# A change to a kernel

A Trainium2 kernel in Tile. Each change is traced through the code before it is run; then its result is given, and at the end why.

## The inputs

From the reference program:

~~~python
D_MODEL = 1024
BATCH = 1
SEQ = 1024
DEPTH = 2
GRID_W = 64
CTX_LEN = 256
W_CONV = D_MODEL
W_LRU = D_MODEL
W_EVEN = W_CONV + W_LRU
N_LRU_HEADS = 8
LRU_HEAD_DIM = W_LRU // N_LRU_HEADS
CONV_WIDTH = 31
CONV_PAD = (15, 15)
SHORT_CONV_WIDTH = 4
SHORT_CONV_PAD = (2, 1)
LRU_C = 8.0
W_POOL = 2 * D_MODEL
POOL_WINDOWS = (2, 4, 8, 16)
N_POOL_GROUPS = len(POOL_WINDOWS)
POOL_GROUP_DIM = W_POOL // N_POOL_GROUPS
N_EVEN = (DEPTH + 1) // 2
N_ODD = DEPTH // 2
RMS_EPS = 1e-6
LN_EPS = 1e-5
kernel_name = "hybrid_conv_rglru_pool_prefix_dit"
_drawn_inputs = setup_inputs
def setup_inputs(seed: int = 0) -> dict:
    key = jax.random.key(seed)
    ks = jax.random.split(key, 32)
    f32 = jnp.float32
    def nrm(k, shape, s):
        return s * jax.random.normal(k, shape, f32)
    ua = jax.random.uniform(ks[20], (N_EVEN, 2, W_LRU), f32, 0.9, 0.999)
    pa = ua ** (1.0 / LRU_C)
    lam = jnp.log(pa) - jnp.log1p(-pa)
    return {
        "x": nrm(ks[0], (BATCH, SEQ, D_MODEL), 1.0),
        "c": nrm(ks[1], (BATCH, D_MODEL), 1.0),
        "ctx": nrm(ks[2], (BATCH, CTX_LEN, D_MODEL), 1.0),
        "c_ctx": nrm(ks[3], (D_MODEL,), 1.0),
        "norm_g": 1.0 + nrm(ks[4], (DEPTH, D_MODEL), 0.1),
        "mod_w": nrm(ks[5], (DEPTH, D_MODEL, 3 * D_MODEL), 0.5 * D_MODEL ** -0.5),
        "mod_b": nrm(ks[6], (DEPTH, 3 * D_MODEL), 0.02),
        "ev_w_in": nrm(ks[7], (N_EVEN, D_MODEL, 3 * W_CONV + 2 * W_LRU), D_MODEL ** -0.5),
        "ev_conv_w": nrm(ks[8], (N_EVEN, CONV_WIDTH, W_CONV), CONV_WIDTH ** -0.5),
        "ev_conv_b": nrm(ks[9], (N_EVEN, W_CONV), 0.02),
        "ev_ln_g": 1.0 + nrm(ks[10], (N_EVEN, W_CONV), 0.1),
        "ev_ln_b": nrm(ks[11], (N_EVEN, W_CONV), 0.02),
        "ev_sconv_w": nrm(ks[12], (N_EVEN, SHORT_CONV_WIDTH, W_LRU), SHORT_CONV_WIDTH ** -0.5),
        "ev_sconv_b": nrm(ks[13], (N_EVEN, W_LRU), 0.02),
        "ev_w_r": nrm(ks[14], (N_EVEN, 2, N_LRU_HEADS, LRU_HEAD_DIM, LRU_HEAD_DIM), LRU_HEAD_DIM ** -0.5),
        "ev_b_r": nrm(ks[15], (N_EVEN, 2, W_LRU), 0.02),
        "ev_w_i": nrm(ks[16], (N_EVEN, 2, N_LRU_HEADS, LRU_HEAD_DIM, LRU_HEAD_DIM), LRU_HEAD_DIM ** -0.5),
        "ev_b_i": nrm(ks[17], (N_EVEN, 2, W_LRU), 0.02),
        "ev_lam": lam,
        "ev_w_out": nrm(ks[18], (N_EVEN, W_EVEN, D_MODEL), W_EVEN ** -0.5),
        "od_w_in": nrm(ks[21], (N_ODD, D_MODEL, 2 * W_POOL), D_MODEL ** -0.5),
        "od_w_grp": nrm(ks[22], (N_ODD, N_POOL_GROUPS, POOL_GROUP_DIM, POOL_GROUP_DIM), POOL_GROUP_DIM ** -0.5),
        "od_scale": 1.0 + nrm(ks[23], (N_ODD, W_POOL), 0.1),
        "od_w_out": nrm(ks[24], (N_ODD, W_POOL, D_MODEL), W_POOL ** -0.5),
        "final_g": 1.0 + nrm(ks[25], (D_MODEL,), 0.1),
    }
def setup_inputs(seed=0):
    import zlib
    import numpy as np
    out = dict(_drawn_inputs(seed))
    spreads = {}
    factors = {'ctx': 9.584,
     'ev_conv_b': 8.0,
     'ev_ln_g': 6.256,
     'ev_ln_b': 32.485,
     'ev_b_r': 51.438,
     'ev_b_i': 25.016,
     'od_scale': 3.492}
    for name, (base, spread) in spreads.items():
        noise = np.random.default_rng([zlib.crc32(name.encode()), seed]).standard_normal(out[name].shape)
        drawn = base * np.exp(spread * noise) if base else spread * noise
        out[name] = __import__('jax').numpy.asarray(drawn.astype(out[name].dtype))
    for name, factor in factors.items():
        out[name] = (out[name] * factor).astype(out[name].dtype)
    return out
~~~

## The kernel

This version passes the check below. Parts that the changes do not touch are left out, as marked.

~~~python
from contextlib import ExitStack
import numpy as np
import concourse.bass as bass
import concourse.tile as tile
from concourse import mybir
from concourse._compat import with_exitstack
F32 = mybir.dt.float32
F32R = mybir.dt.float32r
AF = mybir.ActivationFunctionType
ALU = mybir.AluOpType
PSUM = bass.MemoryType.PSUM
P = 128
S = 1024
C = 256
E = C + S
D = 1024
KT = D // P
H = 512
HALF = (slice(0, H), slice(H, S))
ROW = 64
GROUPS = (1, 3, 2, 0)
WINDOWS = tuple(2 << g for g in GROUPS)
PADW = 8
PW = ROW + 2 * PADW
NR = H // ROW
O_CONVW = 0
O_CONVB = O_CONVW + KT * 31
O_LNG = O_CONVB + KT
O_L4 = O_LNG + KT
O_SCW = O_L4 + KT
O_SCB = O_SCW + KT * 4
O_BR = O_SCB + KT
O_BI = O_BR + 2 * KT
O_LAM = O_BI + 2 * KT
O_NG = O_LAM + 2 * KT
O_MB = O_NG + 2 * KT
O_OS = O_MB + 2 * 3 * KT
O_FG = O_OS + 2 * KT
N_SM = O_FG + KT
KD = 6
KR = KT - KD
KW = 4 // ((KR + 1) // 2)
BOPS = ("b11", "t1", "t2", "b21", "t3", "b22", "t4")
@with_exitstack
def body(ctx, tc, xT, ctxT, cc, ccol, modT, modW, win, gw, wout, wu, grp, wg, wo1, small, edge, ident, outT):
    nc = tc.nc
    mult, add, sub = ALU.mult, ALU.add, ALU.subtract
    base = ctx.enter_context(tc.tile_pool(name="base", bufs=1))
    dpool = ctx.enter_context(tc.tile_pool(name="dpool", bufs=16))
    xpool = ctx.enter_context(tc.tile_pool(name="xpool", bufs=KT))
    wpool = ctx.enter_context(tc.tile_pool(name="wpool", bufs=2))
    tpool = ctx.enter_context(tc.tile_pool(name="tpool", bufs=4))
    apool = ctx.enter_context(tc.tile_pool(name="apool", bufs=2))
    pm = ctx.enter_context(tc.tile_pool(name="pm", bufs=4, space=PSUM))
    pc = ctx.enter_context(tc.tile_pool(name="pc", bufs=1, space=PSUM))
    dram = ctx.enter_context(tc.tile_pool(name="dram", bufs=1, space=bass.MemoryType.DRAM))
    wfold = [dram.tile([4, P, KT, P], F32, tag=f"wfold{g}", name=f"wfold{g}") for g in range(4)]
    yb_raw = [dram.tile([P, S], F32, tag=f"yb_raw{j}", name=f"yb_raw{j}") for j in range(KT)]
    y_raw = [{n: dram.tile([P, 2 * S], F32, tag=f"y_{n}_{p}", name=f"y_{n}_{p}") for n in BOPS} for p in range(2)]
    x1_part = [dram.tile([P, S], F32, tag=f"x1_part{j}", name=f"x1_part{j}") for j in range(KT)]
    def dtile(name, dt=F32):
        return dpool.tile([P, S], dt, tag="d", name=name)
    def xtile(name, dt=F32):
        return xpool.tile([P, S], dt, tag="x", name=name)
    def ttile(name):
        return tpool.tile([P, H], F32, tag="t", name=name)
    def atile(name):
        return apool.tile([P, NR * PW], F32, tag="acc", name=name)
    def psum(name):
        return pm.tile([P, H], F32, tag="mm", name=name)
    def wide(name):
        return pc.tile([P, S], F32, tag="xb", name=name)
    def banks(name, n):
        if n % 2:
            t = wide(name)
            return [t[:, h] for h in HALF]
        return [pc.tile([P, H], F32, tag=f"c{i}", name=f"{name}_{i}") for i in range(2)]
    def split(src, hi, lo, eng):
        return (nc.scalar.copy(hi, src),
                eng.tensor_tensor(out=lo, in0=src, in1=hi.bitcast(F32), op=sub))
    chain = [None]
    def load(out, src):
        with ExitStack() as lctx:
            if chain[0] is not None:
                lctx.enter_context(tc.issue_after(chain[0].ins))
            d = nc.sync.dma_start(out, src)
            if chain[0] is not None:
                chain[0] = d
    def wload(src, name, eng, n=D, out=None):
        raw = wpool.tile([P, n], F32, tag="wr", name=f"wr_{name}")
        load(raw, src)
        if out is None:
            hi = wpool.tile([P, n], F32R, tag="wh", name=f"wh_{name}")
            lo = wpool.tile([P, n], F32R, tag="wl", name=f"wl_{name}")
        else:
            hi, lo = out(f"wh_{name}", F32R), out(f"wl_{name}", F32R)
        split(raw, hi, lo, eng)
        return hi, lo
    def mm3_steps(ps, w, xs, cols, ks=KT):
        hi, lo = w
        xh, xl = xs
        for k in range(ks):
            kc = slice(k * P, (k + 1) * P)
            nc.tensor.matmul(ps, hi[:, kc], xh[k][:, cols], start=(k == 0), stop=False)
            nc.tensor.matmul(ps, hi[:, kc], xl[k][:, cols], start=False, stop=False)
            nc.tensor.matmul(ps, lo[:, kc], xh[k][:, cols], start=False, stop=(k == ks - 1))
            yield
    def mm3(ps, w, xs, cols, ks=KT):
        for _ in mm3_steps(ps, w, xs, cols, ks):
            pass
    sm = base.tile([P, N_SM], F32, name="sm")
    eg = base.tile([P, 4 * 16], F32, name="eg")
    def col(o, n=1):
        return sm[:, o : o + n]
    ones = base.tile([P, P], F32, name="ones")
    nc.vector.memset(ones, 1.0 / D)
    eps_r = base.tile([P, 1], F32, name="eps_r")
    nc.vector.memset(eps_r, 1e-6)
    eps_l = base.tile([P, 1], F32, name="eps_l")
    nc.vector.memset(eps_l, 1e-5)
    tiny = base.tile([P, 1], F32, name="tiny")
    nc.vector.memset(tiny, 1e-34)
    NL = 2 * KT
    lam = col(O_LAM, NL)
    chalf = base.tile([P, NL], F32, name="chalf")
    cneg = base.tile([P, NL], F32, name="cneg")
    sa = base.tile([P, NL], F32, name="sa")
    sb = base.tile([P, NL], F32, name="sb")
    sz = base.tile([P, NL], F32, name="sz")
# ... lines 130 to 145 left out
    def rstd(acc, eps, name, wn=0):
        n = acc.shape[-1]
        ps = psum(f"ms_{name}") if n < H else banks(f"ms_{name}", wn)[0]
        nc.tensor.matmul(ps[:, :n], ones, acc, start=True, stop=True)
        rt = ttile(f"sq_{name}")
        nc.scalar.activation(rt[:, :n], ps[:, :n], AF.Sqrt, bias=eps)
        nc.vector.reciprocal(acc, rt[:, :n])
    def rstd_cols(acc, name, idD, rpool, wn):
# ... lines 154 to 156 left out
        r = rpool.tile([P, H // P], F32, tag="rc", name=f"rc_{name}")[:, :nt]
# ... lines 158 to 160 left out
        nc.vector.reciprocal(r, r)
        t = ttile(f"dg_{name}")[:, :n]
        nc.vector.tensor_tensor(out=t.rearrange("p (c t) -> p c t", t=P),
                                in0=idD.unsqueeze(1).to_broadcast([P, nt, P]),
# ... lines 165 to 167 left out
    m0 = base.tile([P, 2, 3 * KT], F32, name="m0")
    a0 = base.tile([P, 2, KT], F32, name="a0")
    m1 = base.tile([P, 1, 3 * KT], F32, name="m1")
    a1 = base.tile([P, 1, KT], F32, name="a1")
    def mod_tile(t, l, m, raw, vecs, junk):
        for i, vec in enumerate(vecs):
            nc.vector.scalar_tensor_tensor(out=junk, in0=raw, scalar=1.0, in1=vec,
                                           op0=mult, op1=mult, accum_out=t[:, i, m : m + 1])
        n = len(vecs)
        v = t[:, :n, m]
        nc.vector.tensor_tensor(out=v, in0=v, in1=col(O_MB + l * 3 * KT + m).to_broadcast([P, n]), op=add)
    def mod_scale(t, a, l, k):
        n = t.shape[1]
        nc.vector.scalar_tensor_tensor(out=a[:, :, k], in0=t[:, :, KT + k], scalar=1.0,
                                       in1=col(O_NG + l * KT + k).to_broadcast([P, n]), op0=add, op1=mult)
    def load_c(i, t, part=slice(0, D)):
        nc.sync.dma_start(t, cc[i, part].partition_broadcast(P))
        nc.scalar.activation(t, t, AF.Silu)
    def fold(g, raw_tile, out_tile, g_tile=None, w_tile=None):
        g_tile = g_tile or dtile
        gh, gl = [], []
        for i in range(2):
# ... lines 190 to 197 left out
        if w_tile is not None:
            ws = [wload(wu[g, kp], f"wu_{g}_{kp}", nc.gpsimd, out=w_tile[kp]) for kp in range(KT // 2)]
            yield
        for kp in range(KT // 2):
            wh, wl = wload(wu[g, kp], f"wu_{g}_{kp}", nc.gpsimd) if w_tile is None else ws[kp]
            for s in range(2):
                ps = psum(f"fold_{g}_{kp}_{s}")
# ... lines 205 to 215 left out
    def fold_split(g, out_tile, raws, g_high, g_low, w_tile, half_tile):
        gs = []
        for i in range(2):
            hi, lo = g_high[i](f"gh_{g}_{i}", F32R), g_low[i](f"gl_{g}_{i}", F32R)
            load(raws[i], grp[g, i])
            split(raws[i], hi, lo, nc.gpsimd)
            gs += [(hi[:, h], lo[:, h]) for h in HALF]
        yield
        for kp in range(KT // 2):
# ... lines 225 to 227 left out
            for n in range(2):
                hi, lo = half_tile(f"wh_{g}_{kp}_{n}"), half_tile(f"wl_{g}_{kp}_{n}")
                split(raw[:, HALF[n]], hi, lo, nc.gpsimd)
                for s in range(2):
                    ps = pss[s]
# ... lines 233 to 260 left out
                dst = wfold[g][:, :, 2 * kp : 2 * kp + 2, :]
                o = out_tile(f"fo_{g}_{kp}_{s}")
                nc.scalar.copy(o, ps)
                nc.sync.dma_start(dst[:, :, s, :].rearrange("m p c -> p m c"),
                                  o.rearrange("p (m c) -> p m c", c=P))
            yield
    EVAC = 1000
    cpool = tc.alloc_tile_pool(name="cpool", bufs=1)
    cth = [cpool.tile([P, D], F32R, name=f"cth{i}") for i in range(2)]
    ctl = [cpool.tile([P, D], F32R, name=f"ctl{i}") for i in range(2)]
    cL = cpool.tile([P, D], F32, name="cL")
    hh, hl, ch, cl = [], [], [], []
    with ExitStack() as sctx:
        fpool = sctx.enter_context(tc.tile_pool(name="fpool", bufs=6))
        gpool = sctx.enter_context(tc.tile_pool(name="gpool", bufs=5))
        spool = sctx.enter_context(tc.tile_pool(name="spool", bufs=1))
        def fo_tile(name):
            return fpool.tile([P, H], F32, tag="fo", name=name)
        def g_tile(name, dt=F32):
            return gpool.tile([P, D], dt, tag="g", name=name)
        def g_high(name, dt):
            return wpool.tile([P, D], dt, tag="wh", name=name)
        def half_tile(name):
            return tpool.tile([P, H], F32R, tag="t", name=name)
        tags = iter(("wr", "wl", "wh", "wr", "wr", "wl", "wl", "wr"))
        def raw_tile(name, dt=F32):
            return wpool.tile([P, D], dt, tag=next(tags), name=name)
        def both_folds():
            yield from fold_whole(0, fo_tile, g_tile, raw_tile)
            yield from fold_split(1, fo_tile, cx, (g_tile, g_tile), (g_tile, g_high), raw_tile, half_tile)
        folds = both_folds()
        def fold_some(n):
            for _ in range(n):
                next(folds, None)
        cC = spool.tile([P, D], F32, name="cC")
        cx = [spool.tile([P, D], F32, name=f"cx_{i}") for i in range(2)]
        xs = []
        acc = [atile("ssq0"), atile("ssq1")]
        accc = spool.tile([P, C], F32, name="ssqc")
        def sumsq(acc_, v, n, first, name, eng, tile_=ttile):
            if first:
                nc.scalar.activation(acc_[:, :n], v, AF.Square)
            else:
                q = tile_(name)
                nc.scalar.activation(q[:, :n], v, AF.Square)
                eng.tensor_tensor(out=acc_[:, :n], in0=acc_[:, :n], in1=q[:, :n], op=add)
        junk = spool.tile([P, D], F32, name="junk")
        def modulation(k, between=lambda: None):
            raws_ = []
            for m in (k, KT + k):
                raws_.append(dtile(f"mod0_{m}"))
                load(raws_[-1], modT[0, m])
            between()
            for m, raw in zip((k, KT + k), raws_):
                mod_tile(m0, 0, m, raw, (cL, cC), junk)
            mod_scale(m0, a0, 0, k)
        idx = spool.tile([P, P], F32, name="idx")
        ccv = spool.tile([P, KT, 2], F32, name="ccv")
        def mod_row(j):
            ps = psum(f"modr_{j}")[:2, : KR * P]
            for q in range(KT // KW):
                raw = dtile(f"modw_{j}_{q}")
                load(raw[:, : KW * KR * P], modW[j, q])
                for e in range(KW):
                    k = KW * q + e
                    nc.tensor.matmul(ps, ccv[:, k], raw[:, e * KR * P : (e + 1) * KR * P],
                                     start=(k == 0), stop=(k == KT - 1))
            row = ttile(f"modrow_{j}")[:2, : KR * P]
            nc.scalar.copy(row, ps)
            pst = psum(f"modt_{j}")[:, : 2 * KR].rearrange("p (m c) -> p c m", c=2)
            for e in range(KR):
                nc.tensor.matmul(pst[:, :, e], row[:, e * P : (e + 1) * P], idx[:2, :2], start=True, stop=True)
            ms = slice(j * KT + KD, (j + 1) * KT)
            nc.vector.scalar_tensor_tensor(out=m0[:, :, ms], in0=pst, scalar=1.0 / D,
                                           in1=col(O_MB + ms.start, KR).unsqueeze(1).to_broadcast([P, 2, KR]),
                                           op0=mult, op1=add)
        def modulate(k):
            t = xs[k]
            shift = m0[:, 0, k : k + 1]
            for h in range(2):
                nc.vector.scalar_tensor_tensor(out=t[:, HALF[h]], in0=t[:, HALF[h]], scalar=a0[:, 0, k : k + 1],
                                               in1=rx[h], op0=mult, op1=mult)
            th, tl = dtile(f"h0h_{k}", F32R), dtile(f"h0l_{k}", F32R)
            nc.scalar.activation(th, t, AF.Identity, bias=shift)
            nc.vector.scalar_tensor_tensor(out=tl, in0=t, scalar=shift, in1=th.bitcast(F32), op0=add, op1=sub)
            hh.append(th)
            hl.append(tl)
        def modulate_ctx(k):
            i, q4 = k // 4, k % 4
            cs = slice(q4 * C, (q4 + 1) * C)
            nc.vector.tensor_scalar(out=cx[i][:, cs], in0=cx[i][:, cs], scalar1=a0[:, 1, k : k + 1],
                                    scalar2=m0[:, 1, k : k + 1], op0=mult, op1=add)
            ch.append(cth[i][:, cs])
            cl.append(ctl[i][:, cs])
            if q4 == 3:
                cast_ = split(cx[i], cth[i], ctl[i], nc.vector)[0]
            return cast_ if q4 == 3 else None
        def x_load(k):
            t = xtile(f"x_{k}")
            load(t, xT[k])
            xs.append(t)
            for h in range(2):
                sumsq(acc[h], t[:, HALF[h]], H, k == 0, f"xsq_{k}_{h}", nc.vector if h else nc.gpsimd)
        for i in range(2):
            chain[0] = nc.sync.dma_start(cx[i][:1], cc[i : i + 1])
        for i, t in enumerate((cL, cC)):
            ps = banks(f"c_{i}", i)
            for h in range(2):
                nc.tensor.matmul(ps[h], ones[:1], cx[i][:1, HALF[h]], start=True, stop=True)
            for h in range(2):
                nc.scalar.activation(t[:, HALF[h]], ps[h], AF.Silu, scale=float(D))
        def ctx_load(i):
            load(cx[i].rearrange("p (k n) -> p k n", n=C), ctxT[4 * i : 4 * i + 4].rearrange("k p n -> p k n"))
            for q4 in range(4):
                sumsq(accc, cx[i][:, q4 * C : (q4 + 1) * C], C, i + q4 == 0, f"csq_{i}_{q4}", nc.gpsimd, fo_tile)
        def ctx_scale():
            rstd(accc, eps_r, "c")
            for i in range(2):
                v = cx[i].rearrange("p (k n) -> p k n", n=C)
                nc.vector.tensor_tensor(out=v, in0=v, in1=accc.unsqueeze(1).to_broadcast([P, 4, C]), op=mult)
        def ctx_split(i):
            for k in range(4 * i, 4 * i + 4):
                c = modulate_ctx(k)
            return c
        def first_weights():
            fold_some(1)
            load(sm, small)
        fold_some(1)
        modulation(0, first_weights)
        x_load(0)
        x_load(1)
        x_load(2)
        x_load(3)
        fold_some(2)
        x_load(4)
        x_load(5)
        x_load(6)
        modulation(1)
        x_load(7)
        load(ccv, ccol)
        nc.scalar.activation(ccv, ccv, AF.Silu)
        load(idx, ident)
        modulation(2)
        rx = [rstd_cols(acc[h][:, :H], f"x{h}", idx, spool, h) for h in range(2)]
        mod_row(1)
        mod_row(0)
        fold_some(2)
        for k in range(KD, KT):
            mod_scale(m0, a0, 0, k)
        modulation(4)
        fold_some(1)
        modulate(0)
        modulation(3)
        modulation(5)
# ... lines 415 to 425 left out
        ctx_scale()
        wxb = wload(win[3 * KT], "xb0", nc.gpsimd)
        wvg = wload(win[KT], "vg0", nc.gpsimd)
        ctx_split(0)
        with tc.issue_after(ctx_split(1).ins):
            decay_rates()
        chain[0] = None
    last = {}
    def on(eng, f, *args, **kw):
        with ExitStack() as octx:
            if eng in last:
                octx.enter_context(tc.issue_after(last[eng].ins))
            last[eng] = f(*args, **kw)
        return last[eng]
    def act(*args, **kw):
        return on("act", nc.scalar.activation, *args, **kw)
    def cast(dst, src):
        return on("act", nc.scalar.copy, dst, src)
    def gp(*args, **kw):
        return on("pool", nc.gpsimd.tensor_tensor, *args, **kw)
    def mm3_fixed(ps, w, xs, cols):
        hi, lo = w
        xh, xl = xs
        for k in range(KT):
            kc = slice(k * P, (k + 1) * P)
            on("pe", nc.tensor.matmul, ps, hi[:, kc], xh[k][:, cols], start=(k == 0), stop=False)
            on("pe", nc.tensor.matmul, ps, hi[:, kc], xl[k][:, cols], start=False, stop=False)
            on("pe", nc.tensor.matmul, ps, lo[:, kc], xh[k][:, cols], start=False, stop=(k == KT - 1))
            yield
    def all_of(steps):
        for _ in steps:
            pass
    def raw_load(src, name):
        raw = wpool.tile([P, D], F32, tag="wr", name=f"wr_{name}")
        nc.sync.dma_start(raw, src)
        return raw
    def raw_split(raw, name):
        hi = wpool.tile([P, D], F32R, tag="wh", name=f"wh_{name}")
        lo = wpool.tile([P, D], F32R, tag="wl", name=f"wl_{name}")
        cast(hi, raw)
        gp(out=lo, in0=raw, in1=hi.bitcast(F32), op=sub)
        return hi, lo
    us = []
    NT = 15
    wsum = base.tile([P, KT, NT], F32, name="wsum")
    taps = col(O_CONVW, KT * 31).rearrange("p (j k) -> p j k", k=31)
    nc.vector.tensor_tensor(out=wsum, in0=taps[:, :, 0 : 2 * NT : 2], in1=taps[:, :, 1 : 2 * NT : 2], op=add)
    edges = base.tile([P, KT], F32, name="edges")
    edge_junk = base.tile([P, 8], F32, name="edge_junk")
    lnacc = [atile("lnsum0"), atile("lnsum1")]
    fixed = [True]
    def vec(f, **kw):
        return on("vec", f, **kw) if fixed[0] else f(**kw)
    def tap(acc_, src, w, o, dst=None):
        a, b = max(0, -o), H - max(0, o)
        vec(nc.vector.scalar_tensor_tensor, out=(acc_ if dst is None else dst)[:, a:b], in0=src[:, a + o : b + o],
            scalar=w, in1=acc_[:, a:b], op0=mult, op1=add)
        if dst is not None:
            vec(nc.vector.tensor_copy, out=dst[:, b:], in_=acc_[:, b:])
    def conv(j):
        acc_, late = banks(f"conv{j}", 0)
        ue, uo = us[j][:, 0::2], us[j][:, 1::2]
        ub = uo if j >= NSPREAD else both_sum(j)
        bias, edge_ = col(O_CONVB + j), edges[:, j : j + 1]
        w = lambda k: col(O_CONVW + 31 * j + k)
        both = lambda n: wsum[:, j, n : n + 1] if n < NT else w(30)
        vec(nc.vector.tensor_scalar, out=acc_, in0=ue, scalar1=w(15), scalar2=None, op0=mult)
        yield
        vec(nc.vector.tensor_scalar, out=late, in0=uo, scalar1=w(16), scalar2=None, op0=mult)
        yield
        for n in range(NT + 1):
            if n < NT - 1 and n != 7:
                tap(acc_, ue, w(2 * n + 1), n - 7)
                yield
            if n != 8:
                tap(late, uo, w(2 * n), n - 8)
                yield
        if ub is uo:
            edge_sum(j)
            vec(nc.vector.tensor_tensor, out=uo, in0=uo, in1=ue, op=add)
            yield
        tap(acc_, ue, w(2 * NT - 1), NT - 1 - 7, ue)
        yield
        vec(nc.vector.scalar_tensor_tensor, out=acc_, in0=ub, scalar=both(7), in1=ue, op0=mult, op1=sub)
        yield
        vec(nc.vector.scalar_tensor_tensor, out=ue, in0=ue, scalar=bias, in1=late, op0=add, op1=add)
# ... lines 512 to 516 left out
        for i, n in enumerate([n for n in range(NT) if n not in (7, 8)]):
            tap((acc_, late)[i % 2], ub, both(n), n - 7)
            yield
        tap(acc_, ub, both(NT), NT - 7, uo)
        yield
        vec(nc.vector.scalar_tensor_tensor, out=uo, in0=uo, scalar=bias, in1=late, op0=add, op1=add)
# ... lines 523 to 525 left out
    NSPREAD = 5
    def vadd(**kw):
        return vec(nc.vector.tensor_tensor, **kw)
    def ln_sums(by=vadd):
        for j in range(summed[0], ended[0]):
            for h in range(2):
                first = us[0][:, HALF[h]] if j == 1 else lnacc[h][:, :H]
                by(out=lnacc[h][:, :H], in0=first, in1=us[j][:, HALF[h]], op=add)
        summed[0] = max(summed[0], ended[0])
    def edge_sum(j):
        vec(nc.vector.scalar_tensor_tensor, out=edge_junk, in0=us[j][:, 1::2][:, H - 8 :], scalar=-1.0,
            in1=taps[:, j, 0:16:2], op0=mult, op1=mult, accum_out=edges[:, j : j + 1])
    def spread_sum():
        j = spread_[0]
        edge_sum(j)
        vec(nc.vector.tensor_tensor, out=cL[:, HALF[j % 2]], in0=us[j][:, 1::2], in1=us[j][:, 0::2], op=add)
        spread_[0] += 1
    def both_sum(j):
        while spread_[0] <= j:
            spread_sum()
        return cL[:, HALF[j % 2]]
    def at_rest():
        while spread_[0] < min(whole_[0], ended[0] + 2, NSPREAD):
            spread_sum()
    going, begun, whole_ = [iter(())], [0], [0]
    def fill(n):
        while n > 0:
            try:
                next(going[0])
                n -= 1
            except StopIteration:
                if begun[0] >= whole_[0]:
                    return
                going[0] = conv(begun[0])
                begun[0] += 1
    with ExitStack() as actx:
        upool = actx.enter_context(tc.tile_pool(name="upool", bufs=4, reuse_waits="tile"))
        lpool = actx.enter_context(tc.tile_pool(name="lpool", bufs=1))
        L = [lpool.tile([P, E], F32, tag=f"l{i}", name=f"l{i}") for i in range(6)]
        def utile(name, dt=F32):
            return upool.tile([P, E], dt, tag="u", name=name)
        def first_tap(j, src, dst):
            act(dst, src, AF.Identity, bias=col(O_SCB + j), scale=col(O_SCW + 4 * j + 2))
        def other_taps(j, src, dst, between=0):
            n = src.shape[-1]
            for k, o in ((0, -2), (1, -1), (3, 1)):
                a, b = max(0, -o), n - max(0, o)
                vec(nc.vector.scalar_tensor_tensor, out=dst[:, a:b], in0=src[:, a + o : b + o],
                    scalar=col(O_SCW + 4 * j + k), in1=dst[:, a:b], op0=mult, op1=add)
                fill(between)
        def rec_tanh(st):
            j, uc, gates, roots = st
            for d in range(2):
                act(roots[d], gates[2 * d], AF.Tanh, scale=chalf[:, d * KT + j : d * KT + j + 1])
        def rec_exp(st):
            j, uc, gates, roots = st
            for d in range(2):
                act(gates[2 * d], gates[2 * d], AF.Exp, scale=cneg[:, d * KT + j : d * KT + j + 1])
        def rec_root(st):
            for d in range(2):
                act(st[3][d], st[3][d], AF.Sqrt, bias=tiny)
        def rec_input(st, d):
            iu = st[2][2 * d + 1]
            gp(out=iu, in0=iu, in1=st[1], op=mult)
        def rec_scaled(st, d):
            iu = st[2][2 * d + 1]
            gp(out=iu, in0=iu, in1=st[3][d], op=mult)
        def rec_scan(st, d):
            at, iu = st[2][2 * d : 2 * d + 2]
            vec(nc.vector.scalar_tensor_tensor, out=iu, in0=at, scalar=1.0, in1=iu, op0=add, op1=mult)
            if d == 0:
                ctx_, lat = slice(0, C), slice(C, E)
                first = iu[:, C - 1 : C]
            else:
                ctx_, lat = slice(C - 1, None, -1), slice(E - 1, C - 1, -1)
                first = iu[:, 0:1]
            vec(nc.vector.tensor_tensor_scan, out=iu[:, ctx_], data0=at[:, ctx_], data1=iu[:, ctx_],
                initial=0.0, op0=mult, op1=add)
            vec(nc.vector.tensor_tensor_scan, out=iu[:, lat], data0=at[:, lat], data1=iu[:, lat],
                initial=first, op0=mult, op1=add)
        def rec_sum(st, by):
            hs, hb = st[2][1], st[2][3]
            by(out=hs[:, C:], in0=hs[:, C:], in1=hb[:, C:], op=add)
            nc.sync.dma_start(yb_raw[st[0]], hs[:, C:])
# ... lines 610 to 637 left out
        for j in range(KT):
# ... lines 639 to 648 left out
            wva = raw_split(raw_load(win[j], f"va{j}"), f"va{j}")
            sg = [ttile(f"sg{j}_{h}") for h in range(2)]
            act(sg[0], vg[0], AF.Sigmoid)
            all_of(mm3_fixed(vg[1], w, (hh, hl), HALF[1]))
# ... lines 653 to 659 left out
            gwh, gwl = [tpool.tile([P, H], F32R, tag="t", name=f"w{n}_gw{j}") for n in "hl"]
            raw = wpool.tile([P, H], F32, tag="wr", name=f"wr_gw{j}")
# ... lines 662 to 723 left out
        def gb_weights(j):
            src, name = ((win[4 * KT + j], f"gb{j}") if j < KT else
                         (wout[j - KT, 1], f"wob{j - KT}") if j < 2 * KT else
                         (win[2 * KT + (0, KT // 2)[j - 2 * KT]], f"ga{(0, KT // 2)[j - 2 * KT]}"))
            gws[j] = raw_split(raw_load(src, name), name)
        def gb_product(j, w):
            if j == 4:
                gps[j] = (lambda t: [t[:, h] for h in HALF])(wide(f"gb{j}"))
            else:
                gps[j] = [psum(f"gb{j}_{h}") for h in range(2)]
            for h in range(2):
                all_of(mm3_fixed(gps[j][h], w, (hh, hl), HALF[h]))
        sbs = {}
        def gb_silu(j):
            sbs[j] = [ttile(f"sb{j}_{h}") for h in range(2)]
            for h in range(2):
                act(sbs[j][h], gps[j][h], AF.Silu)
# ... lines 741 to 757 left out
        hi = wpool.tile([P, D], F32R, tag="wh", name="wh_gb4")
        lo = wpool.tile([P, D], F32R, tag="wl", name="wl_gb4")
# ... lines 760 to 767 left out
    vpool = ctx.enter_context(tc.tile_pool(name="vpool", bufs=2, reuse_waits="tile"))
    d2pool = ctx.enter_context(tc.tile_pool(name="d2pool", bufs=16, reuse_waits="tile"))
    def d2tile(name, dt=F32):
        return d2pool.tile([P, S], dt, tag="d2", name=name)
    hpool = ctx.enter_context(tc.tile_pool(name="hpool", bufs=1))
    m1p = hpool.tile([P, 2 * KT, 2], F32, name="m1p")
    cH = hpool.tile([P, H], F32, name="cH")
    def vtile(name):
        return vpool.tile([P, H], F32, tag="v", name=name)
    KH = KT // 2
    def operand(ops, name, alloc, x):
        hi = [alloc(f"{x}_{name}h{i}", F32R) for i in range(2)]
        lo = [alloc(f"{x}_{name}l{i}", F32R) for i in range(2)]
        halves = lambda ts: [t[:, h] for t in ts for h in HALF]
        ops[name] = halves(hi), halves(lo)
    def split_op(ops, name, i, src):
        hi, lo = ops[name]
        return split(src, hi[i], lo[i], nc.vector)
    def block_sums(b11, b12, b21, b22, t3, eng):
        eng.tensor_tensor(out=t3, in0=b22, in1=b12, op=sub)
        eng.tensor_tensor(out=b12, in0=b12, in1=b11, op=sub)
        eng.tensor_tensor(out=b11, in0=b22, in1=b12, op=sub)
        eng.tensor_tensor(out=b21, in0=b21, in1=b11, op=sub)
        return dict(t2=b11, t1=b12, t3=t3, t4=b21, b22=b22)
    loaded = [None]
    def wquad_begin(src, name, ring):
        raw = []
        for i in range(2):
            r = wpool.tile([P, D], F32, tag="wr", name=f"wr_{name}_{i}")
# ... lines 797 to 800 left out
        def op(v, i):
            t = ring(f"wq_{name}_{i}")
            split(v, t[:, HALF[0]], t[:, HALF[1]], nc.vector)
            return t
        s3 = ttile(f"ws_{name}")
        nc.vector.tensor_tensor(out=s3, in0=a11, in1=a21, op=sub)
        nc.vector.tensor_tensor(out=a21, in0=a21, in1=a22, op=add)
        p1, p5 = op(a11, 1), op(a21, 5)
        nc.vector.tensor_tensor(out=a11, in0=a21, in1=a11, op=sub)
        def rest():
            p6, p2, p7 = op(a11, 6), op(a12, 2), op(s3, 7)
            nc.vector.tensor_tensor(out=a12, in0=a12, in1=a11, op=sub)
            p3 = op(a12, 3)
            return p1, p2, p3, op(a22, 4), p5, p6, p7
        return rest
    def wquad(src, name, ring, late=False):
        raw = []
        for i in range(2):
            r = wpool.tile([P, D], F32, tag="wr", name=f"wr_{name}_{i}")
# ... lines 820 to 823 left out
        def op(v, i):
            t = ring(f"wq_{name}_{i}")
            split(v, t[:, HALF[0]], t[:, HALF[1]], nc.vector)
            return t
        p1 = op(a11, 1)
        if late:
            p4 = op(a22, 4)
        s3 = ttile(f"ws_{name}")
        nc.vector.tensor_tensor(out=s3, in0=a11, in1=a21, op=sub)
        nc.vector.tensor_tensor(out=a21, in0=a21, in1=a22, op=add)
# ... lines 834 to 845 left out
        return p1, p2, p3, p4, p5, p6, p7
    def prod(ps, w, op, first, last):
        xh, xl = op
        for k in range(KH):
            hi, lo = w[:, k * P : (k + 1) * P], w[:, H + k * P : H + (k + 1) * P]
            nc.tensor.matmul(ps, hi, xh[k], start=(first and k == 0), stop=False,
                             skip_group_check=not first)
            nc.tensor.matmul(ps, hi, xl[k], start=False, stop=False, skip_group_check=not first)
            mm = nc.tensor.matmul(ps, lo, xh[k], start=False, stop=(k == KH - 1),
                                  skip_group_check=not first)
        return mm
    def quad(w, name, ops, put, ahead=None):
# ... lines 858 to 885 left out
    def keep_part(parts, name, i, x):
        parts[i] = ttile(f"s{i}_{name}")
        nc.scalar.copy(parts[i], x)
    def wr_tile(name):
        return wpool.tile([P, D], F32, tag="wr", name=name)
    bh, bl = [], []
    def gated(n, between):
        th, tl = d2tile(f"ybh{n}", F32R), d2tile(f"ybl{n}", F32R)
        for h in range(2):
            y = vtile(f"yr{n}_{h}")
            nc.sync.dma_start(y, yb_raw[n][:, HALF[h]])
            vec(nc.vector.tensor_tensor, out=y, in0=y, in1=sbs[n][h], op=mult)
            cast(th[:, HALF[h]], y)
            fill(1)
            vec(nc.vector.tensor_tensor, out=tl[:, HALF[h]], in0=y, in1=th[:, HALF[h]].bitcast(F32), op=sub)
            fill(between)
        bh.append(th)
        bl.append(tl)
# ... lines 904 to 920 left out
    def wob_evict(m, h):
        v = ttile(f"wo_{m}_{h}")
        act(v, wob_ps[m][h], AF.Identity, scale=m0[:, 0, 2 * KT + m : 2 * KT + m + 1])
        t = vtile(f"xp{m}_{h}")
        nc.sync.dma_start(t, xT[m][:, HALF[h]])
        gp(out=t, in0=t, in1=v, op=add)
        nc.sync.dma_start(x1_part[m][:, HALF[h]], t)
    lnmu, lnsq = {}, {}
    def ln_mean(h):
        lnmu[h], lnsq[h] = banks(f"mu{h}", h)
        on("pe", nc.tensor.matmul, lnmu[h], ones, lnacc[h][:, :H], start=True, stop=True)
    lsq = {}
    def ln_square(j, h):
        v = us[j][:, HALF[h]]
        vec(nc.vector.tensor_tensor, out=v, in0=v, in1=lnmu[h], op=sub)
        if j == 0:
            act(lnsq[h], v, AF.Square)
        else:
            lsq[j, h] = ttile(f"lsq{j}_{h}")
            act(lsq[j, h], v, AF.Square)
    def ln_add(j, h):
        if j > 0:
            vec(nc.vector.tensor_tensor, out=lnacc[h][:, :H] if j == KT - 1 else lnsq[h],
                in0=lnsq[h], in1=lsq.pop((j, h)), op=add)
    lnrt, lnr = {}, {}
    def ln_root(h):
        ps, lnr[h] = banks(f"ms_ln{h}", h)
        on("pe", nc.tensor.matmul, ps, ones, lnacc[h][:, :H], start=True, stop=True)
        lnrt[h] = ttile(f"sq_ln{h}")
        act(lnrt[h], ps, AF.Sqrt, bias=eps_l)
    def ln_scale(h):
        vec(nc.vector.reciprocal, out=lnr[h], in_=lnrt[h])
        for j in range(KT):
            v = us[j][:, HALF[h]]
            vec(nc.vector.tensor_tensor, out=v, in0=v, in1=lnr[h], op=mult)
    def ln_silu(j, h):
        v = us[j][:, HALF[h]]
        act(v, v, AF.Silu, bias=col(O_L4 + j), scale=col(O_LNG + j))
# ... lines 959 to 991 left out
    def ga_product(j, w, h):
        gaps[j, h] = psum(f"ga{j}_{h}")
        all_of(mm3_fixed(gaps[j, h], w, (hh, hl), HALF[h]))
    def ga_silu(j, h):
        act(gaps[j, h], gaps[j, h], AF.Silu)
    def ga_evict(j, h):
        v = us[j][:, HALF[h]]
        vec(nc.vector.tensor_tensor, out=v, in0=v, in1=gaps[j, h], op=mult)
# ... lines 1000 to 1014 left out
    def mod_halves():
        for q in range(2):
            load_c(0, cH, HALF[q])
            for k in range(KT):
                for n in (k, KT + k):
                    raw = ttile(f"mod1_{n}_{q}")
                    nc.sync.dma_start(raw, modT[1, n, :, HALF[q]])
                    nc.vector.scalar_tensor_tensor(out=raw, in0=raw, scalar=1.0, in1=cH, op0=mult, op1=mult,
# ... lines 1023 to 1032 left out
    def ring_w(name):
        nonlocal ring_n
        tag = ("wh", "wl", "d", "d")[ring_n % 4]
        ring_n += 1
        return dtile(name, F32R) if tag == "d" else wpool.tile([P, D], F32R, tag=tag, name=name)
# ... lines 1038 to 1041 left out
    for i in range(KH):
        for j in (i, KH + i) if i else ():
            w = wload(win[2 * KT + j], f"ga{j}", nc.gpsimd)
            if j == KT - 1:
                w0 = wquad_begin([wout[q, 0] for q in range(2)], "woa0", ring_w)
# ... lines 1047 to 1055 left out
        split_op(ya, "b21", i, b21)
        t1, t2, t3, t4 = b11, ttile(f"yat2_{i}"), b12, b21
        nc.vector.tensor_tensor(out=t1, in0=b12, in1=b11, op=sub)
        nc.vector.tensor_tensor(out=t3, in0=b22, in1=b12, op=sub)
# ... lines 1060 to 1065 left out
        for _ in range((6, 6, 4, 0)[i]):
            next(mods)
    def wo_weights(m):
        return wquad([wout[m + i, 0] for i in range(2)], f"woa{m}", ring_w)
    w0 = w0()
    for name in BOPS[4:]:
        operand(ya, name, dtile, "ya")
        for i in range(KH):
            split_op(ya, name, i, kept[name][i])
    x1 = [None] * KT
    nacc = [atile("n1acc0"), atile("n1acc1")]
    def square_acc(acc_, v, first, name):
        if first:
            nc.scalar.activation(acc_, v, AF.Square)
        else:
            q = ttile(name)[:, : v.shape[-1]]
            nc.scalar.activation(q, v, AF.Square)
            nc.vector.tensor_tensor(out=acc_, in0=acc_, in1=q, op=add)
    def woa(m, w, ahead):
        for q in range(2):
            x1[m + q] = xtile(f"x1_{m + q}")
        def put(i, h, x, part):
            v, dr = x1[m + i][:, HALF[h]], x1_part[m + i][:, HALF[h]]
            if part != 1:
                nc.sync.dma_start(v, dr)
            nc.vector.scalar_tensor_tensor(out=v, in0=x, scalar=m0[:, 0, 2 * KT + m + i : 2 * KT + m + i + 1],
                                           in1=v, op0=mult, op1=add)
            if part != 0:
                nc.sync.dma_start(dr, v)
                square_acc(nacc[h][:, :H], v, (m, i) == (0, h), f"n1q{m}_{i}_{h}")
# ... lines 1096 to 1098 left out
    nc.sync.dma_start(eg, edge)
    fold2 = fold(2, wr_tile, vtile, d2tile, [None, None, dtile, dtile])
    fold3 = fold(3, wr_tile, vtile, d2tile, [dtile] * 4)
    for m in range(0, KT, 2):
        w0 = woa(m, w0, (lambda: wo_weights(m + 2)) if m < KT - 2 else None)
    dsh = hpool.tile([P, KH], F32, name="dsh")
# ... lines 1105 to 1109 left out
        for _ in f:
            pass
    def ring_x(name):
        return xpool.tile([P, S], F32R, tag="x", name=name)
    first_ring = iter(["wh", "wl", "wh", "wl"])
    def ring_first(name):
        tag = next(first_ring, None)
        return dtile(name, F32R) if tag is None else wpool.tile([P, D], F32R, tag=tag, name=name)
    def v_weights(m, ring):
        return wquad([wfold[(m + i) // 4][(m + i) % 4].rearrange("p k c -> p (k c)") for i in range(2)], f"v{m}", ring)
    bx = {}
    def split_x(name, i, src, shift, eng):
        hi, lo = bx[name]
        if shift is None:
            split(src, hi[i], lo[i], eng)
        else:
            nc.scalar.activation(hi[i], src, AF.Identity, bias=shift)
            nc.vector.scalar_tensor_tensor(out=lo[i], in0=src, scalar=shift, in1=hi[i].bitcast(F32), op0=add, op1=sub)
    def scaled(h, k):
        v = x1[k][:, HALF[h]]
        nc.vector.scalar_tensor_tensor(out=v, in0=v, scalar=a1[:, 0, k : k + 1], in1=rs[h], op0=mult, op1=mult)
        return v
    def shift(k):
        return m1[:, 0, k : k + 1]
    for name in ("b11", "b21"):
        operand(bx, name, dtile, "x")
    for name in ("t2", "t1", "t3", "b22"):
        operand(bx, name, d2tile, "x")
    operand(bx, "t4", dtile, "x")
    for i in range(KH):
        split_x("b11", i, scaled(0, i), shift(i), None)
    wv0 = v_weights(0, ring_first)
    for i in range(KH):
        b11, b21 = x1[i][:, HALF[0]], scaled(0, KH + i)
        split_x("b21", i, b21, shift(KH + i), None)
        b12, b22 = scaled(1, i), scaled(1, KH + i)
        t = block_sums(b11, b12, b21, b22, ttile(f"xt3_{i}"), nc.vector)
        split_x("t1", i, t["t1"], None, nc.vector)
        split_x("t2", i, t["t2"], shift(KH + i), None)
# ... lines 1149 to 1152 left out
    def rows(t):
        return t.rearrange("p (r t) -> p r t", t=ROW)
# ... lines 1155 to 1186 left out
    NK = 2 * KT
    ys = [None] * NK
    stored = [None]
    def y_store(m, name, v):
        part, i = divmod(m // 2, KH)
        stored[0] = nc.sync.dma_start(y_raw[part][name][:, i * H : (i + 1) * H], v)
    def y_blocks(m):
        return [ys[m + q][:, h] for q in range(2) for h in HALF]
    def y_keep(m):
        b11, b12, b21, b22 = y_blocks(m)
        for name, v in (("b11", b11), ("b21", b21), ("b22", b22)):
            y_store(m, name, v)
    def y_sums(m):
        t = block_sums(*y_blocks(m), vtile(f"yt3_{m}"), nc.vector)
        for name in ("t1", "t2", "t3", "t4"):
            y_store(m, name, t[name])
# ... lines 1203 to 1217 left out
    def y_operands(part, raws, names=BOPS, alloc=None):
        for name in names:
            y_operand(yops[part], part, name, next(raws),
                      alloc or (dtile if name in ("b11", "b21", "t4") else d2tile))
    def wo_ring(tags):
        def ring(name):
            tag = next(tags)
            if tag == "d":
                return dtile(name, F32R)
            if tag == "x":
                return xpool.tile([P, S], F32R, tag="x", name=name)
            return wpool.tile([P, D], F32R, tag=tag, name=name)
        return ring
    def wo1_weights(part, m):
        return wquad([wo1[m + i, part] for i in range(2)], f"wo{part}_{m}", wo1_ring,
                     part == 1 and m >= KT - 4)
    wo1_ring = wo_ring(iter(["x", "x", "x", "wh", "wl", "wh", "wl"] + ["wh", "wl", "d", "d"] * 14))
    vps, silu = [], [None]
    for m in range(0, NK, 2):
        wv = wv0 if m == 0 else v_weights(m, ring_x)
        if m == 0:
            for i in range(4):
                vp = wpool.tile([P, D], F32, tag=("wh", "wl")[i % 2], name=f"vp{i}")[:, : NR * PW]
                vp = vp.rearrange("p (r t) -> p r t", t=PW)
                nc.gpsimd.memset(vp[:, :, 0:PADW], 0.0)
                nc.gpsimd.memset(vp[:, :, PADW + ROW : PW], 0.0)
                vps.append(vp)
        parts = {}
        def to_tokens(i, h, x, part):
            if part is None:
                nc.scalar.copy(token[i][h], rows(x))
            elif part == 0:
                keep_part(parts, f"v{m}", i, x)
            else:
                nc.vector.tensor_tensor(out=token[i][h], in0=rows(x), in1=rows(parts[i]), op=add)
        def to_gate(i, h, x, part):
            v = ys[m + i][:, HALF[h]]
            if part == 0:
                keep_part(parts, f"g{m}", i, x)
                return
            if part == 1:
                if m == NK - 2 and i == 1:
                    nc.scalar.copy(v, x)
                    x = v
                nc.vector.tensor_tensor(out=v, in0=x, in1=parts[i], op=add)
                x = v
            silu[0] = nc.scalar.activation(v, x, AF.Silu)
# ... lines 1265 to 1269 left out
        for i in range(2):
            ys[m + i] = dtile(f"y{m + i}")
        if m == 0:
            cL2 = dtile("cL2")
            load_c(0, cL2)
        elif m <= KT:
            n = 2 * KT + m - 2
            for q in range(2):
                raw = dtile(f"mod1_{n + q}")
                nc.sync.dma_start(raw, modT[1, n + q])
                mod_tile(m1, 1, n + q, raw, (cL2,), raw)
# ... lines 1281 to 1295 left out
    GAINED = (1, 2, 3)
    def square_fin(m, h, cols, v):
        first = fin[h] is None
        if first:
            fin[h] = atile(f"fin{h}")
        square_acc(fin[h][:, cols], v, first, f"fq{m}_{h}_{cols.start}")
        if m in GAINED:
            nc.scalar.activation(v, v, AF.Identity, scale=col(O_FG + m))
    def gated(k, v, x):
        return nc.vector.scalar_tensor_tensor(out=v, in0=x, scalar=m1[:, 0, 2 * KT + k : 2 * KT + k + 1],
                                              in1=v, op0=mult, op1=add)
    def copied(name, x):
        t = ttile(f"b_{name}")
        nc.scalar.copy(t, x)
        return t
# ... lines 1311 to 1328 left out
        def nxt():
            if m < KT - 2:
                with tc.issue_after(stored[0].ins):
                    return wo1_weights(0, m + 2)
            w = wo1_weights(1, 0)
            y_operands(1, iter([xtile]), BOPS[3:4])
            return w
# ... lines 1336 to 1342 left out
    def x2_load(m):
        with tc.issue_after(loaded[0].ins):
            for k in (m, m + 1):
                x1[k] = (xtile if k < KH else dtile)(f"x2_{k}")
                nc.sync.dma_start(x1[k], x1_part[k])
    x2_load(0)
    for m in range(0, KT - 4, 2):
        def put(i, h, x, part):
            v = x1[m + i][:, HALF[h]]
            if i == 1 and part == 1:
                x = copied(f"wo1_{m}", x)
            gated(m + i, v, x)
            if part != 0:
                square_fin(m + i, h, slice(0, H), v)
        def ahead():
            if m == 0:
                y_operands(1, iter([None] * 3), BOPS[4:])
            w = wo1_weights(1, m + 2)
            x2_load(m + 2)
            return w
        w = quad(w, f"wo1_{m}", yops[1], put, ahead)
    ops = yops[1]
    def prod_cols(ps, wp, op, first, last, cols):
        xh, xl = op
        return prod(ps[:, cols], wp, ([v[:, cols] for v in xh], [v[:, cols] for v in xl]), first, last)
    after = [None]
    def ordered(f, *args, **kw):
        with ExitStack() as octx:
            if after[0] is not None:
                octx.enter_context(tc.issue_after(after[0].ins))
            after[0] = f(*args, **kw)
    def square(k, cols):
        q = ttile(f"fq{k}_{cols.start}")[:, : cols.stop - cols.start]
        nc.scalar.activation(q, x1[k][:, cols], AF.Square)
        return q
    def fin_add(cols, q):
        h = cols.start // H
        acc_ = fin[h][:, cols.start - h * H : cols.stop - h * H]
        return nc.vector.tensor_tensor(out=acc_, in0=acc_, in1=q, op=add)
    def fin_cols(cols, ps):
        n, h = cols.stop - cols.start, cols.start // H
        off, nt = cols.start - h * H, n // P
        sums = ps[0][:, :nt]
        for c in range(nt):
            nc.tensor.matmul(sums[:, c : c + 1], fin[h][:, off + c * P : off + (c + 1) * P], ones[:, 0:1],
                             start=True, stop=True)
        r = hpool.tile([P, nt], F32, tag=f"rc_{cols.start}", name=f"rc_{cols.start}")
        nc.scalar.activation(r, sums, AF.Sqrt, bias=eps_r)
        return ps[1][:, -n:], r
    def fin_root(cols, root, r):
        n = root.shape[-1]
        ordered(nc.vector.reciprocal, r, r)
        t = ttile(f"dg_{cols.start}")[:, :n]
        ordered(nc.vector.tensor_tensor, out=t.rearrange("p (c t) -> p c t", t=P),
                in0=idD.unsqueeze(1).to_broadcast([P, n // P, P]),
                in1=r.unsqueeze(2).to_broadcast([P, n // P, P]), op=mult)
        nc.tensor.matmul(root, ones, t, start=True, stop=True)
        rr = dtile(f"rr_{cols.start}")[:, :n]
        nc.scalar.copy(rr, root)
        return root, rr
# ... lines 1403 to 1447 left out
    wb, _, _ = last_half0(m, wa, ahead)
    _, mm, after[0] = last_half0(m + 2, wb)
    nc.scalar.activation(dsh[:, 0:1], fin[0][:, 0:1], AF.Sqrt)
    fps = [banks(f"fin_ms{h}", h) for h in range(2)]
    first, second = slice(H, H + H // 2), slice(H + H // 2, S)
    whole, local = slice(0, H), [slice(0, H // 2), slice(H // 2, H)]
    def product(w, op, c, part, start):
        nonlocal mm
        with tc.issue_after(mm.ins):
            mm = prod_cols(c, w, ops[op], start, not start, part)
    def p5(m, w, c, part, cols):
        product(w[4], "t1", c, part, True)
        s3 = ttile(f"s3_l{m}_{cols.start}")[:, : cols.stop - cols.start]
        nc.scalar.copy(s3, c[:, part])
        ordered(gated, m + 1, x1[m + 1][:, cols], s3)
        return square(m + 1, cols)
    def p3(m, w, c, part, cols):
        product(w[2], "b22", c, part, False)
        ordered(gated, m, x1[m][:, cols], c[:, part])
        return square(m, cols)
# ... lines 1468 to 1474 left out
    q4 = p3(m, wa, c4, whole, HALF[1])
# ... lines 1476 to 1489 left out
    for _ in out0:
# ... lines 1491 to 1493 left out
        for _ in fin_out(cols, *root):
            pass
def layout(i):
    f = lambda a: np.ascontiguousarray(np.asarray(a))
    def cols(w):
        k, m = w.shape
        return w.reshape(k // P, P, m // P, P).transpose(2, 1, 0, 3).reshape(m // P, P, k)
    def vec(v):
        v = np.asarray(v)
        return v.reshape(-1, P).T
    x = np.asarray(i["x"])[0]
    cx = np.asarray(i["ctx"])[0]
# ... lines 1506 to 1539 left out
    edge = np.tile(edge.reshape(1, 64), (P, 1))
# ... lines 1541 to 1559 left out
def kernel(**inputs):
# ... lines 1561 to 1564 left out
    for name, a in arrays.items():
        args.append(nc.dram_tensor(name, a.shape, mybir.dt.from_np(a.dtype), kind="ExternalInput").ap())
    args.append(nc.dram_tensor("outT", (KT, P, S), F32, kind="ExternalOutput").ap())
# ... lines 1568 to 1573 left out
~~~

## The check

Each version is built for the chip and then run in the instruction-level simulator with its race detector on. The run must end, and the outputs must be finite and agree with the reference within bounds. A version can fail by a data race, a semaphore race, a deadlock, NaN or inf, wrong values, a read of memory that it has not written, or a refusal by the build. The simulator fills memory that was never written with NaN and refuses most reads of bytes that still belong to an earlier tile. Tile gives a tile its slot at its first write; tiles of one tag take their slots in the order in which the code first writes them, while other ready work may be reordered; a deadlock over slots is found when the kernel is built.

## Change 1, to the kernel above

~~~diff
--- before.py
+++ after.py
@@ -297,11 +297,11 @@
         xs = []
         acc = [atile("ssq0"), atile("ssq1")]
         accc = spool.tile([P, C], F32, name="ssqc")
-        def sumsq(acc_, v, n, first, name, eng, tile_=ttile):
+        def sumsq(acc_, v, n, first, name, eng):
             if first:
                 nc.scalar.activation(acc_[:, :n], v, AF.Square)
             else:
-                q = tile_(name)
+                q = ttile(name)
                 nc.scalar.activation(q[:, :n], v, AF.Square)
                 eng.tensor_tensor(out=acc_[:, :n], in0=acc_[:, :n], in1=q[:, :n], op=add)
         junk = spool.tile([P, D], F32, name="junk")
@@ -371,8 +371,14 @@
                 nc.scalar.activation(t[:, HALF[h]], ps[h], AF.Silu, scale=float(D))
         def ctx_load(i):
             load(cx[i].rearrange("p (k n) -> p k n", n=C), ctxT[4 * i : 4 * i + 4].rearrange("k p n -> p k n"))
-            for q4 in range(4):
-                sumsq(accc, cx[i][:, q4 * C : (q4 + 1) * C], C, i + q4 == 0, f"csq_{i}_{q4}", nc.gpsimd, fo_tile)
+            q = (junk, cC)[i]
+            nc.scalar.activation(q, cx[i], AF.Square)
+            q = [q[:, n * C : (n + 1) * C] for n in range(4)]
+            if i == 0:
+                nc.gpsimd.tensor_tensor(out=accc, in0=q[0], in1=q[1], op=add)
+                q = q[2:]
+            for v in q:
+                nc.gpsimd.tensor_tensor(out=accc, in0=accc, in1=v, op=add)
         def ctx_scale():
             rstd(accc, eps_r, "c")
             for i in range(2):
~~~

### Trace

1. The diff, hunk by hunk.
 - Hunk 1: `sumsq` loses its parameter `tile_=ttile`, and its temporary is now always `ttile(name)`, from tag "t" of `tpool`.
 - Hunk 2: `ctx_load(i)` keeps its load into `cx[i]`. The four `sumsq` calls on 256-column pieces, whose temporaries came from `fo_tile` (tag "fo", 6 slots), are gone. One ScalarE Square now covers all of `cx[i]` and writes `junk` for i = 0 or `cC` for i = 1. GpSimd adds then go into `accc`. No PSUM bank, hand-written semaphore or DRAM tile is touched.

2. Callers of the narrowed `sumsq`. The printed callers were `x_load` and `ctx_load`. `x_load` passes `acc[h], t[:, HALF[h]], H, k == 0, f"xsq_{k}_{h}", nc.vector if h else nc.gpsimd`, which is exactly six arguments, so its temporary stays a "t" tile as before. `ctx_load` was the only printed call with a seventh argument, and it no longer calls `sumsq`. Lines 415 to 425 are left out and are not guessed at.

3. Shapes. `cx` is `spool.tile([P, D], F32)`, so 128 x 1024. `junk` and `cC` are both `spool.tile([P, D], F32, ...)`. The Square therefore has equal input and output, both in SBUF and both fp32. The slices `q[:, n * C : (n + 1) * C]` for n = 0..3 are columns 0:256, 256:512, 512:768 and 768:1024. Each matches `accc`, which is [128, 256]. The load packs four context tiles of 256 columns as `p (k n)`, so each slice is one channel tile, as in the removed loop.

4. The sums by hand.
 - i = 0: `accc = q0 + q1`, then the list becomes `q[2:]`, so `accc += q2` and `accc += q3`.
 - i = 1: the `if` is skipped, and the loop adds all four slices of the second half.
 - The total is eight squares. The old code wrote square 0 straight into `accc` and added 1 to 7 in the same order, so even the fp32 order of additions is kept. Provided the i = 0 call precedes the i = 1 call, as the old `i + q4 == 0` also required, no square is dropped or doubled.

5. Is `accc` read before it is written? Its first writer was a ScalarE Square and is now the GpSimd add `out=accc, in0=q[0], in1=q[1]`, which does not take `accc` as an input. Its operands are halves of `junk` just written by the Square over all 1024 columns. Nothing unwritten is read.

6. Is `junk` free? It is the `out` of `scalar_tensor_tensor` in `mod_tile`, where only `accum_out` matters, and no printed line reads it. Earlier VectorE writes followed by the ScalarE write form a WAW pair on one tile, and Tile tracks that from access history. If a later VectorE write came after the GpSimd reads, it would be a tracked WAR pair. It is one tile object written again, so no slot is reallocated and no stale-owner read can arise.

7. Is `cC` free at i = 1? This is the risky overwrite, because `cC` holds SiLU of the context conditioning vector, broadcast over partitions. Its reader is `mod_tile(m0, 0, m, raw, (cL, cC), junk)` inside `modulation`. If any `modulation(k)` came after `ctx_load(1)`, m0[:, 1, m] would be formed from squared context and the values would be wrong.
 The calls in code order are `modulation(0, first_weights)`, `modulation(1)`, `modulation(2)`, `modulation(4)`, `modulation(3)`, `modulation(5)`. With `KD = 6`, channel tiles 0 to 5 need this path, and that is the full set. Tiles 6 and 7 come from `mod_row(1)` and `mod_row(0)`, which read `ccv` and `modW`, not `cC`.
 No `ctx_load` call stands among the printed lines before `modulation(5)`. The calls must lie in the left-out 415 to 425, before `ctx_scale()`. By then the last needed read of `cC` has been traced, and the ScalarE overwrite becomes a WAR dependency on VectorE's reads.

8. Later readers of `cC`. `conv` and `spread_sum` reuse `cL`, which lives in `cpool` and is untouched. The second layer makes its own `cL2` and `cH` through `load_c`. `modulate_ctx` reads `a0`, `m0` and `cx`. The initial write of `cC` reads `cx[1][:1]` long before. The residual gates use `m0[:, 0, 2 * KT + m]`, the latent column. `mod_row` handles only j = 0 and 1. The third group (2*KT onwards) for index 0 has its producer outside the printed lines, possibly in 415 to 425 or later. Could that producer read `cC` as well as `cL`? The context vector's gate is used by no printed line, since `x1` and `wob_evict` take only index 0, so even a corrupted m0[:, 1, 2*KT+..] would have no printed reader. An unseen read cannot be decided from here.

9. `cx` itself. The Square reads `cx[i]` before `ctx_scale` rescales it in place. The VectorE multiply in `ctx_scale` follows in code order, so its WAR against ScalarE is tracked. `fold_split` uses `cx` as its raw buffers through `load(raws[i], grp[g, i])`, but the order of that load against `load(cx[i]...)` is unchanged by the diff.

10. Slots and deadlock. Seven "fo" temporaries disappear and no new slot is requested. The fold outputs still take "fo" tiles in code order with fewer competitors. The Square at i = 1 waits for `modulation(5)`, whose loads and VectorE work come earlier in the code. No earlier instruction waits on the Square, so no cycle forms. `chain[0]` orders only the Sync loads, and their sequence is unchanged.

11. Engine neighbours and legality. Each GpSimd add reads and writes SBUF only. `accc = accc + v` is elementwise in place, and the Trainium skill's page "GPSIMD Engine Reference" gives core k its own 16 partitions for ordinary compute, so consecutive adds never read another core's partitions; Tile also makes the waits. The ScalarE-to-GpSimd handoff is a RAW on `junk` or `cC`, also tracked. The ScalarE page allows a 64K free dimension in SBUF, and 1024 is far inside it. Space does not grow.

12. Weighing. No fault follows from the printed lines. The riskiest new access is the Square into `cC`, closed by `modulation(5)` as the last of the six `modulation` calls under `KD = 6`. What remains open is a hidden use of `cC` or `junk` in the left-out lines. The forecast is that the version passes with the same sums as before.

Verdict before the run: it passes the check (chance of passing: 90 in 100).

### Result

The version passed the check.

## Why change 1 passed

A near version deadlocked:

~~~text
DeadlockException: Deadlock detected!
Tile csq_0_585 (needed by I-586, InstActivation from kernel.py::375) is waiting for a slot of tag 'd' of pool 'dpool' (bufs=16); all of that tag's slots are held by h0h_0_474, h0h_1_502, h0h_2_508, h0h_3_514, h0h_4_520, h0h_5_526, h0h_6_532, h0h_7_538, h0l_0_475, h0l_1_503, h0l_2_509, h0l_3_515, h0l_4_521, h0l_5_527, h0l_6_533, h0l_7_539.
Tile wr_gw0_916 (needed by I-917, InstDMACopy from kernel.py::668) is waiting for a slot of tag 'wr' of pool 'wpool' (bufs=2); all of that tag's slots are held by wr_va0_870, wr_xb1_908.
If the tiles on a line above must be live at the same time, raise bufs= for their tag or give some of them another tag.
[cut]
~~~

From that version to this one:

~~~diff
--- before.py
+++ after.py
@@ -372,5 +372,5 @@
         def ctx_load(i):
             load(cx[i].rearrange("p (k n) -> p k n", n=C), ctxT[4 * i : 4 * i + 4].rearrange("k p n -> p k n"))
-            q = dtile(f"csq_{i}")
+            q = (junk, cC)[i]
             nc.scalar.activation(q, cx[i], AF.Square)
             q = [q[:, n * C : (n + 1) * C] for n in range(4)]
~~~

The place most likely to break was where the squared context goes. `q = (junk, cC)[i]` reuses two `spool` tiles already in place, so the Square asks for no ring slot. The near version instead wrote `q = dtile(f"csq_{i}")`, tag "d" with 16 buffers. Its message shows `csq_0_585` waiting while all 16 slots are held by `h0h_0` to `h0h_7` and `h0l_0` to `h0l_7`. `modulate` creates these as `th`/`tl` and appends them to `hh` and `hl`, which later products such as `mm3_fixed(vg[1], w, (hh, hl), HALF[1])` still read. None can be released before those products; likely they in turn sit behind the context work that waits for `csq_0`. The message's second wait, for `wr_gw0_916`, is likely a consequence.

The rule comes from the message: a tag whose slots are all held by live tiles gives none to a new tile.

The reuse is also sound in value. `modulation(k)` reads `cC` for k = 0 to 5 and tiles 6 and 7 use `ccv`; `junk` only receives the discarded product of `mod_tile`. Both tiles are 128 x 1024 fp32, like `cx[i]`, and Tile orders the overwrite after tracked readers.

The trace in hindsight. Steps 7 and 10 decided it: `cC` has had its six `modulation` readers, and "no new slot is requested", which is exactly what separates the two versions. Step 10 never looked at how full tag "d" is.

Step 5 is false in "halves of `junk`": `q[0]` and `q[1]` are 256 of 1024 columns, quarters. Step 6 is false as worded in "no printed line reads it": the new GpSimd adds read `junk`, as the step itself later says.

Steps 7 and 8 rested on left-out lines for the `ctx_load` calls and a possible further reader of `cC`. The near version's message puts `csq_0` after all eight `h0h`/`h0l` pairs. The pass leaves no harmful hidden reader visible in the simulator; nothing was run on a chip.

To carry over. When a scratch result is moved to other storage, count the live holders of the target tag at that point; when it is put in an existing tile instead, list that tile's remaining readers and check that its last needed read comes earlier in the code.
